# A change to a kernel

A Trainium2 kernel in raw Bass. Each change is traced through the code before it is run; then its result is given, and at the end why.

## The inputs

From the reference program:

~~~python
D_MODEL = 1024
BATCH = 1
SEQ = 512
DEPTH = 1
DEC_BATCH = 8
DEC_SEQ = 1
PAST_LEN = 4096
PAGE_SIZE = 128
MIX_WIDTH = D_MODEL
GM_WIDTH = MIX_WIDTH // 2
CV_WIDTH = MIX_WIDTH - GM_WIDTH
GM_HEADS = 4
GM_HEAD_DIM = GM_WIDTH // GM_HEADS
CHUNK = 128
CV_GROUPS = 4
CONV_WIDTH = 31
IN_COLS = 2 * GM_WIDTH + 2 * CV_WIDTH
N_MEM = 256
XA_HEADS = 4
XA_HEAD_DIM = D_MODEL // XA_HEADS
N_GROUPS = 4
EXPERTS_PER_GROUP = 8
TOP_K_IN_GROUP = 2
EXPERT_FF = D_MODEL // 4
EPS = 1e-6
kernel_name = "hymba_gmlp_conformer_memxattn_hmoe_step"
~~~

The reference program's inputs, by name, type and shape:

~~~text
x_prompt: float32 [1, 512, 1024]
x_sample: float32 [8, 1, 1024]
mem_prompt: float32 [1, 256, 1024]
cache_conv: float32 [1, 8, 30, 512]
cache_mem_k: float32 [1, 8, 256, 4, 256]
cache_mem_v: float32 [1, 8, 256, 4, 256]
norm_mix_g: float32 [1, 1024]
w_in: float32 [1, 1024, 2048]
gm_ln_g: float32 [1, 4, 128]
gm_ln_b: float32 [1, 4, 128]
gm_ws: float32 [1, 4, 128, 128]
gm_bs: float32 [1, 4, 128]
conv_w: float32 [1, 31, 512]
conv_b: float32 [1, 512]
cv_ln_g: float32 [1, 512]
cv_ln_b: float32 [1, 512]
w_out: float32 [1, 1024, 1024]
norm_mem_g: float32 [1, 1024]
norm_xa_g: float32 [1, 1024]
xa_wq: float32 [1, 1024, 1024]
xa_wk: float32 [1, 1024, 1024]
xa_wv: float32 [1, 1024, 1024]
xa_wo: float32 [1, 1024, 1024]
norm_ffn_g: float32 [1, 1024]
router_g: float32 [1, 1024, 4]
router_g_b: float32 [1, 4]
router_e: float32 [1, 1024, 4, 8]
router_e_b: float32 [1, 4, 8]
exp_w1: float32 [1, 4, 8, 1024, 256]
exp_w3: float32 [1, 4, 8, 1024, 256]
exp_w2: float32 [1, 4, 8, 256, 1024]
final_norm_g: float32 [1024]
~~~

## The kernel

This version passes the check below. Parts that the changes do not touch are left out, as marked.

~~~python
from contextlib import ExitStack
import numpy as np
import concourse.bass as bass
from concourse import mybir
F32 = mybir.dt.float32
F32R = mybir.dt.float32r
I32 = mybir.dt.int32
ALU = mybir.AluOpType
ACT = mybir.ActivationFunctionType
AX_X = mybir.AxisListType.X
P = 128
D = 1024
KT_D = D // P
SEQ = 512
NS = 8
T = SEQ + NS
HT = T // 2
TILES = [(0, P), (P, P), (2 * P, P), (3 * P, P), (SEQ, NS)]
NT = len(TILES)
GM = 512
HEADS = 4
TAPS = 31
PAST = TAPS - 1
MEM = 256
XH_DIM = 256
NG, NE = 4, 8
EXPERTS = NG * NE
FF = 256
EPS = 1e-6
# ... lines 30 to 36 stand in the diff
COLS = PAIRS + MORE_ITEMS // 2 + 2
KEY = 2048
RING = 5
EXPERT_BYTES = 3 * SLOT_BYTES
NOBODY = 1 << 20
SCALE = float(XH_DIM) ** -0.5
W_IN_COLS = [1024, 1536, 1280, 1792, 512, 768, 0, 256]
STREAM = ([("x", 0), ("x", 1)] + [("w_in", i) for i in range(8)] + [("mem", 0)]
          + [("wk", i) for i in range(4)] + [("wv", i) for i in range(4)] + [("w_out", i) for i in range(4)]
          + [("wq", i) for i in range(4)] + [("wo", 0), ("wo", 1)] + [("kc", i) for i in range(NS)]
          + [("vc", i) for i in range(NS)] + [("wo", 2), ("wo", 3)])
# ... lines 48 to 64 stand in the diff
ROWS_A = {"mix_g": 0, "mem_g": 8, "xa_g": 16, "ffn_g": 24, "conv_b": 32, "cv_g": 36, "cv_b": 40}
N_ROWS_A = 44
N_ROWS_B = TAPS * 4
def mm_after(n):
    kind, i = WEIGHTS[n]
    return MM_AT[(kind, 2 * i + 1)] + 1
def trunk_kernel(nc, a, outs):
    (y_prompt, y_sample, conv_prompt, conv_sample, gmv_prompt, gmv_sample, mem_k_out, mem_v_out) = outs
    x_rows = nc.dram_tensor("x_rows", (T, D), F32, kind="Internal").ap()
    y_rows = nc.dram_tensor("y_rows", (2 * T, D), F32, kind="Internal").ap()
    with ExitStack() as ctx:
        def sem(name):
            return ctx.enter_context(nc.semaphore(name))
# ... lines 78 to 84 left out
        def at(name, shape, dt, offset):
            return nc.alloc_sbuf_tensor_at(name, shape, dt, offset=offset)
        def sb(name, shape, dt=F32):
            return at(name, shape, dt, room(4 * int(np.prod(shape[1:]))))
        raw_at = [room(SLOT_BYTES) for _ in range(RAW)]
        extra_at = room(SLOT_BYTES)
# ... lines 91 to 94 left out
        ROW = 4 * T
        xh_at, xl_at, x_at, ch_at, cl_at = (room(8 * ROW) for _ in range(5))
# ... lines 97 to 99 left out
        cH = at("cH", [P, 8, T], F32R, ch_at)
        cL = at("cL", [P, 8, T], F32R, cl_at)
        glu_at = room(4 * 4 * (PAST + SEQ + NS))
        glu = at("glu", [P, 4, PAST + T], F32, glu_at)
        kT_at = room(SLOT_BYTES)
        v_at = room(SLOT_BYTES)
        kT = at("kT", [P, 8, MEM], F32, kT_at)
        vm = at("vm", [P, 2, D], F32, v_at)
        ident = sb("ident", [P, P])
        ones = sb("ones", [P, P])
# ... lines 110 to 116 left out
        cols_a = sb("cols_a", [P, N_ROWS_A])
        cols_b = sb("cols_b", [P, TAPS, 4])
        rstd = sb("rstd", [P, 2, HT])
        sumsq = sb("sumsq", [P, T])
        z_at = room(2 * ROW)
        zt = [at(f"zt{i}", [P, T], F32, z_at + i * ROW) for i in range(2)]
        s_at = room(2048 + 4 * 4 * NS * TAPS)
        v_s = at("v_s", [P, GM], F32, s_at)
        conv_s = at("conv_s", [P, 4, NS, TAPS], F32, s_at + 2048)
        stats = sb("stats", [P, NT, 4, 6])
        mv = sb("mv", [P, NT, 4, 2])
        ws00 = sb("ws00", [P, HEADS])
        vsT = sb("vsT", [P, HEADS, NS])
        m_ss = sb("m_ss", [P, 2])
# ... lines 131 to 137 left out
        ids = sb("ids", [P, COLS], I32)
        gids = sb("gids", [P, COLS], I32)
        rs_slot = sb("rs_slot", [P, COLS])
        rs_now = sb("rs_now", [P, 2])
        g_idx = sb("g_idx", [P, 2], I32)
        s_idx = sb("s_idx", [P, 2], I32)
        gk = sb("gk", [P, KT_D])
        more_of = sb("more_of", [P, MORE_ITEMS], I32)
# ... lines 146 to 154 stand in the diff
        ws_rows = at("ws_rows", [P, HEADS, P], F32, kT_at)
        cache_rows = at("cache_rows", [4 * PAST, 2, GM], F32, v_at)
        tail = at("tail", [PAST + NS, GM], F32, kT_at)
        v_raw = cHf[:, 0:4, :]
        v_tok = at("v_tok", [P, 4, GM], F32, ch_at + 4 * ROW)
        u_act = cLf[:, 0:4, :]
        conv = cLf[:, 4:8, :]
# ... lines 162 to 176 left out
        def route(name, shape, dt=F32):
# ... lines 178 to 229 left out
        ps = [ctx.enter_context(nc.psum_tensor(f"ps{i}", [P, 2, 512], F32)) for i in range(4)]
        mm = ps[0:2]
        tv = [ps[2][:, b, :] for b in range(2)]
        ta = [ps[3][:, b, :] for b in range(2)]
        landed = [sem(f"landed{i}") for i in range(RAW)]
        params_in = sem("params_in")
        consts_in = sem("consts_in")
        rows_in = sem("rows_in")
        pool_made = sem("pool_made")
# ... lines 239 to 241 left out
        mm_ready = sem("mm_ready")
        mm_used = sem("mm_used")
        tv_ready = sem("tv_ready")
        tv_used = sem("tv_used")
        ta_ready = sem("ta_ready")
        ta_used = sem("ta_used")
        own = sem("own")
        xh_ready = sem("xh_ready")
        xl_ready = sem("xl_ready")
        sq_ready = sem("sq_ready")
        sq_added = sem("sq_added")
        rs_root = sem("rs_root")
# ... lines 254 to 260 stand in the diff
        v_norm = sem("v_norm")
        v_ready = sem("v_ready")
        v_scaled = sem("v_scaled")
# ... lines 264 to 266 left out
        k_stored = [sem(f"k_stored{i}") for i in range(2)]
        tail_stored = sem("tail_stored")
        gmv_stored = sem("gmv_stored")
        vm_stored = sem("vm_stored")
        m_mean = sem("m_mean")
        m_root = sem("m_root")
# ... lines 273 to 281 stand in the diff
        v_half = sem("v_half")
        v_both = sem("v_both")
        v_added = sem("v_added")
# ... lines 285 to 333 left out
        y_out = [sem(f"y_out{i}") for i in range(NT)]
        y_saved = sem("y_saved")
# ... lines 336 to 342 stand in the diff
                  "wq": w2d["xa_wq"], "wo": w2d["xa_wo"]}
        w1 = a["exp_w1"][0].rearrange("g e (p k) f -> (g e) p (k f)", k=KT_D)
        w3 = a["exp_w3"][0].rearrange("g e (p k) f -> (g e) p (k f)", k=KT_D)
        w2 = a["exp_w2"][0].rearrange("g e (p k) f -> (g e) p (k f)", k=2)
        def vc_free(eng, s):
            eng.wait_ge(v_both, s + 1)
        block = ctx.enter_context(nc.Block())
        @block.sync
        def _(sp):
            def load(c):
                kind, i = STREAM[c]
                slot = raw[c % RAW]
                if c >= RAW:
# ... lines 356 to 362 left out
                    elif was == "kc":
                        sp.wait_ge(tv_used, TV_AT[f"qb{wi}1"] + 1)
# ... lines 365 to 368 left out
                if kind == "x":
                    src = a["x_prompt"][0].rearrange("(c t p) d -> c p t d", c=2, p=P)[i]
                elif kind == "mem":
                    src = a["mem_prompt"][0].rearrange("(t p) d -> p t d", p=P)
                elif kind in ("kc", "vc"):
                    src = a["cache_mem_k" if kind == "kc" else "cache_mem_v"][0, i].rearrange(
                        "(t p) h d -> p t (h d)", p=P)
                else:
# ... lines 377 to 383 stand in the diff
                    sp.dma_start(conv_sample[0, :, 0:PAST - 1, :], a["cache_conv"][0, :, 1:PAST, :]).then_inc(out_stored, 16)
                if c == 16:
# ... lines 386 to 392 stand in the diff
                if 17 <= c < 21:
                    h = c - 17
                    sp.wait_ge(mm_used, MM_AT[("wk", 2 * h + 1)] + 1)
                    sp.dma_start(mem_k_out[0, 0, :, h, :].rearrange("(t p) d -> p t d", p=P),
                                 zt[h % 2][:, 0:2 * XH_DIM].rearrange("p (t d) -> p t d", t=2)).then_inc(k_stored[h % 2], 16)
                if c == 24:
                    sp.wait_ge(mm_used, MM_AT[("wv", 7)] + 1)
                    sp.dma_start(mem_v_out[0, 0].rearrange("(t p) h d -> p t (h d)", p=P), vm[:]).then_inc(vm_stored, 16)
            def wait(s, value):
                sp.wait_ge(s, value)
                sp.sem_inc(sp_waits, 1)
            def load_gate_up(s, e):
                dst = w13[s][:].rearrange("p w k f -> p w (k f)")
                for n, src in enumerate((w1, w3)):
                    sp.dma_start(dst[:, n:n + 1, :], src[bass.ds(e, 1)].rearrange("o p f -> p o f")).then_inc(w13_in[s], 16)
# ... lines 408 to 446 left out
            rows = y_rows.rearrange("(t k) d -> t k d", k=2)
            for t, (t0, n) in enumerate(TILES):
                sp.dma_start(yr[t][0:n], rows[t0:t0 + n]).then_inc(yr_in[t], 16)
            for t, (t0, n) in enumerate(TILES):
                sp.wait_ge(y_out[t], 1)
                dst = y_prompt[0, t0:t0 + n, :] if t < 4 else y_sample[:, 0, :]
                sp.dma_start(dst, yo[t][0:n]).then_inc(y_saved, 16)
# ... lines 454 to 456 left out
            sp.wait_ge(gmv_stored, 32)
            sp.wait_ge(vm_stored, 16)
            for i in range(2):
                sp.wait_ge(k_stored[i], 32)
        @block.scalar
# ... lines 462 to 469 stand in the diff
            act.dma_start(cache_rows[:], a["cache_conv"][0].rearrange("(c s) k w -> (s k) c w", c=2)).then_inc(rows_in, 16)
            for dst, src in ((bs_all[:], a["gm_bs"]), (ln_g[:].rearrange("p (h c) -> p h c", h=HEADS), a["gm_ln_g"]),
                             (ln_b[:].rearrange("p (h c) -> p h c", h=HEADS), a["gm_ln_b"])):
                act.dma_start(dst, src[0:1].broadcast_to([P, HEADS, P])).then_inc(consts_in, 16)
            act.dma_start(ws00[:], a["gm_ws"][0:1, :, 0, 0].broadcast_to([P, HEADS]),
                          allow_slow_non_contiguous=True).then_inc(consts_in, 16)
            ta_n = [0]
            def take(name):
                assert TA_ORDER[ta_n[0]] == name
                ta_n[0] += 1
                act.wait_ge(ta_ready, ta_n[0])
                return ta[(ta_n[0] - 1) % 2]
            def split_h(n):
                slot = raw_in(act, WEIGHTS[n])
                if n >= 2:
                    act.wait_ge(mm_ready, mm_after(n - 2))
                act.activation(w_h[n % 2][:], slot[:], ACT.Copy).then_inc(h_ready, 1)
            def square(k, n0):
                if n0 + k >= 2:
# ... lines 489 to 495 stand in the diff
                act.activation(xT[:, 4:8, t0:t0 + n], src.rearrange("p (k t) -> p k t", k=4)[:, :, 0:n],
                               ACT.Copy).then_inc(ta_used, 1)
            split_h(0)
            act.wait_ge(tv_used, TV_AT[f"x{NT - 1}"] + 1)
            act.wait_ge(ta_used, NT)
            for k in range(8):
                act.activation(xH[:, k, :], xT[:, k, :], ACT.Copy,
                               scale=cols_a[:, ROWS_A["mix_g"] + k:ROWS_A["mix_g"] + k + 1]).then_inc(xh_ready, 1)
# ... lines 504 to 506 left out
            for n in range(8):
                if n >= 1:
                    split_h(n + 1)
                for m in (2 * n, 2 * n + 1):
# ... lines 511 to 514 left out
                    if m >= 8:
                        i = m - 8
                        act.wait_ge(mm_used, MM_AT[("w_in", m)] + 1)
                        dst = v_raw[:, i, :] if i < 4 else u_act[:, i - 4, :]
                        act.activation(dst, zt[i % 2][:], ACT.Gelu_apprx_tanh).then_inc(z_act, 1)
                    if m == 11:
                        src = take("tail")
                        act.activation(tail[:], src[0:PAST + NS, 0:GM], ACT.Copy).then_inc(ta_used, 1)
            act.wait_ge(v_mean, 1)
            act.activation(mv[:, :, :, 1], mv[:, :, :, 1], ACT.Sqrt).then_inc(v_root, 1)
            for i in range(4):
                act.wait_ge(tv_ready, TV_AT[f"mem{i}"] + 1)
                src = tv[TV_AT[f"mem{i}"] % 2].rearrange("p (k t) -> p k t", k=2)
                for kk in range(2):
                    k = 2 * i + kk
                    act.activation(xH[:, k, 0:MEM], src[:, kk, :], ACT.Copy,
                                   scale=cols_a[:, ROWS_A["mem_g"] + k:ROWS_A["mem_g"] + k + 1]).then_inc(xh_ready, 1)
            slot = raw_in(act, ("mem", 0))
            for t in range(2):
                if t:
                    act.wait_ge(mem_sq, 1)
                act.activation(mem_junk[:], slot[:, t * D:(t + 1) * D], ACT.Square,
# ... lines 537 to 560 stand in the diff
                split_h(n + 1)
                for k in (2 * (n - 16), 2 * (n - 16) + 1):
                    act.wait_ge(mm_used, MM_AT[("w_out", k)] + 1)
                    act.activation(xH[:, k, :], xT[:, k, :], ACT.Copy,
                                   scale=cols_a[:, ROWS_A["xa_g"] + k:ROWS_A["xa_g"] + k + 1]).then_inc(xh_ready, 1)
                    if k == 0:
# ... lines 567 to 573 stand in the diff
            for b in range(2):
                src = take(f"qs{b}")
                act.activation(q_s[:, 512 * b:512 * b + 512], src[0:NS, :], ACT.Copy).then_inc(ta_used, 1)
            for j in range(4 + 1):
                if j < 4:
                    act.wait_ge(p_max, j + 1)
                    if j >= 2:
                        act.wait_ge(ta_ready, TA_AT[f"pt{j - 2}1"] + 1)
# ... lines 582 to 586 left out
                    last.then_inc(mm_used, 1)
# ... lines 588 to 599 left out
            for s in range(NS):
                slot = raw_in(act, ("vc", s))
                if s >= 2:
                    act.wait_ge(v_added, s - 1)
                for h in range(HEADS):
                    c = slice(h * XH_DIM, (h + 1) * XH_DIM)
                    last = act.activation(v_part[s % 2][:, c], slot[:, c], ACT.Copy,
                                          scale=s_pT[:, 0, s * HEADS + h:s * HEADS + h + 1])
# ... lines 608 to 681 left out
        def _(dve):
            own_n = [0]
            def link(ins):
                own_n[0] += 1
                ins.then_inc(own, 1)
                dve.wait_ge(own, own_n[0])
            tv_n = [0]
            def take(name):
                assert TV_ORDER[tv_n[0]] == name, (name, TV_ORDER[tv_n[0]])
                tv_n[0] += 1
                dve.wait_ge(tv_ready, tv_n[0])
                return tv[(tv_n[0] - 1) % 2]
            def split_l(n):
                dve.wait_ge(h_ready, n + 1)
                slot = raw_in(dve, WEIGHTS[n])
                if n >= 2:
                    dve.wait_ge(mm_ready, mm_after(n - 2))
                dve.tensor_tensor(w_l[n % 2][:], slot[:], w_h[n % 2][:].bitcast(F32), ALU.subtract).then_inc(l_ready, 1)
            def mm_take(key):
                m = MM_AT[key]
                dve.wait_ge(mm_ready, m + 1)
# ... lines 703 to 710 stand in the diff
            dve.memset(ones[:], 1.0).then_inc(dve_made, 1)
            dve.memset(mv[:], 1.0).then_inc(dve_made, 1)
            dve.memset(rs5[:], 1.0).then_inc(dve_made, 1)
            for j, (t0, n) in enumerate(TILES):
                if j == NT - 1:
                    src = take("cols_a")
                    dve.tensor_copy(cols_a[:], src[:, 0:N_ROWS_A]).then_inc(tv_used, 1)
                    src = take("cols_b")
                    dve.tensor_copy(cols_b[:].rearrange("p k i -> p (k i)"), src[:, 0:N_ROWS_B]).then_inc(tv_used, 1)
# ... lines 720 to 722 left out
            dve.memset(glu[:, :, 0:PAST], 0.0).then_inc(dve_made, 1)
            split_l(0)
            dve.wait_ge(tv_used, TV_AT[f"x{NT - 1}"] + 1)
            dve.wait_ge(ta_used, NT)
            def moving_l(k, n_h, row):
                dve.wait_ge(xh_ready, n_h)
                g = ROWS_A[row] + k
                dve.scalar_tensor_tensor(xL[:, k, :], xT[:, k, :], cols_a[:, g:g + 1], xH[:, k, :].bitcast(F32),
                                         ALU.mult, ALU.subtract).then_inc(xl_ready, 1)
            for k in range(8):
# ... lines 733 to 758 stand in the diff
                dve.tensor_tensor(glu[:, g, PAST:PAST + T], glu[:, g, PAST:PAST + T], zt[g % 2][:],
                                  ALU.mult).then_inc(glu_ready, 1)
            LINEAR, GATES = (0, 1, 4, 5), (2, 3, 6, 7)
            for n in range(8):
                if n >= 1:
                    split_l(n + 1)
                for m in (2 * n, 2 * n + 1):
                    src = mm_take(("w_in", m))[:, :, 0:HT]
                    if m in LINEAR:
                        if m == 0:
                            dve.wait_ge(dve_made, 4)
                        dst = glu[:, LINEAR.index(m), PAST:PAST + T]
                    else:
                        c = GATES.index(m) if m in GATES else m - 4
                        if 2 <= c < 6:
                            dve.wait_ge(glu_ready, c - 1)
                        if c >= 6:
                            dve.wait_ge(z_act, c - 1)
                        dst = zt[c % 2][:]
                    dve.tensor_tensor(dst.rearrange("p (b t) -> p b t", b=2), src, rstd[:], ALU.mult).then_inc(mm_used, 1)
                    if m - 1 in GATES:
                        gate(GATES.index(m - 1))
                    if m == 1:
                        src = take("ws")
                        dve.wait_ge(consts_in, 16 * 4)
                        dve.tensor_copy(wsT[:].rearrange("p h i -> p (h i)"), src).then_inc(tv_used, 1)
                        for c in range(2):
# ... lines 786 to 793 stand in the diff
                            src = take(f"v{j}")[0:n_t]
                            dve.tensor_copy(v_tok[:, j, :] if j < 4 else v_s[0:n_t], src)
                            for h in range(HEADS):
                                last = dve.bn_stats(stats[0:n_t, j, h, :], src[:, h * P:(h + 1) * P])
                            last.then_inc(tv_used, 1)
                            dve.wait_ge(tv_used, TV_AT[f"v{j}"] + 1)
                            for h in range(HEADS):
                                last = dve.bn_aggr(mv[0:n_t, j, h, :], stats[0:n_t, j, h, :])
                            link(last)
            dve.tensor_scalar(mv[:, :, :, 1], mv[:, :, :, 1], EPS, None, ALU.add).then_inc(v_mean, 1)
            for i in range(4):
                src = take(f"mem{i}").rearrange("p (k t) -> p k t", k=2)
                for kk in range(2):
                    k = 2 * i + kk
                    dve.wait_ge(xh_ready, 8 + 2 * i + 2)
# ... lines 809 to 813 left out
            link(dve.reciprocal(mv[:, :, :, 1], mv[:, :, :, 1]))
            for j, (t0, n_t) in enumerate(TILES):
                for h in range(HEADS):
                    row = (v_tok[:, j, :] if j < 4 else v_s[0:n_t])[:, h * P:(h + 1) * P]
                    last = dve.tensor_scalar(row, row, mv[0:n_t, j, h, 0:1], mv[0:n_t, j, h, 1:2], ALU.subtract, ALU.mult)
                last.then_inc(v_norm, 1)
# ... lines 820 to 826 stand in the diff
                    dve.wait_ge(tail_stored, 32)
                dve.tensor_copy(kT[:, 2 * h:2 * h + 2, :], src.rearrange("p (k t) -> p k t", k=2)).then_inc(tv_used, 1)
            def gated_mix(h):
                src = take(f"mix{h}")
                bias = bs_all[:, h:h + 1, :].broadcast_to([P, 4, P])
                tmp = sumsq[:, 0:SEQ]
                dve.tensor_tensor(tmp.rearrange("p (c t) -> p c t", c=4), src.rearrange("p (c t) -> p c t", c=4),
                                  bias, ALU.add).then_inc(tv_used, 1)
                dve.wait_ge(tv_used, TV_AT[f"mix{h}"] + 1)
# ... lines 836 to 860 stand in the diff
                        last = dve.tensor_scalar(vsT[:, h, :], src[:, h * NS:(h + 1) * NS], ws00[:, h:h + 1],
                                                 bs_all[:, h, 0:1], ALU.mult, ALU.add)
                    last.then_inc(tv_used, 1)
# ... lines 864 to 892 stand in the diff
                    src = mm_take(("w_out", k))[:, :, 0:HT]
                    xk = xT[:, k, :].rearrange("p (b t) -> p b t", b=2)
                    dve.tensor_tensor(xk, src, xk, ALU.add).then_inc(mm_used, 1)
# ... lines 896 to 902 stand in the diff
            dve.tensor_tensor(router[:], router[:], fg, ALU.mult).then_inc(rg_ready, 1)
            for n in range(20, 24):
                split_l(n + 1)
                for k in (2 * (n - 20), 2 * (n - 20) + 1):
                    src = mm_take(("wq", k))[:, :, 0:HT]
                    dve.tensor_tensor(qT[:, k, :].rearrange("p (b t) -> p b t", b=2), src, rstd[:], ALU.mult).then_inc(mm_used, 1)
# ... lines 909 to 913 left out
            def score_norm(j):
                dve.wait_ge(mm_used, MM_AT[("score", j)] + 1)
# ... lines 916 to 1167 left out
        def _(pe):
            tv_n, ta_n = [0], [0]
            def open_tv(name):
                assert TV_ORDER[tv_n[0]] == name, (name, TV_ORDER[tv_n[0]])
                if tv_n[0] >= 2:
                    pe.wait_ge(tv_used, tv_n[0] - 1)
                tv_n[0] += 1
                return tv[(tv_n[0] - 1) % 2]
            def open_ta(name):
                assert TA_ORDER[ta_n[0]] == name, (name, TA_ORDER[ta_n[0]])
                if ta_n[0] >= 2:
                    pe.wait_ge(ta_used, ta_n[0] - 1)
                ta_n[0] += 1
                return ta[(ta_n[0] - 1) % 2]
            def open_mm(key):
                m = MM_AT[key]
                if m >= 2:
                    pe.wait_ge(mm_used, m - 1)
                return mm[m % 2]
            def turn(out, src, n=P):
                return pe.transpose(out, src, ident[0:n, 0:n])
# ... lines 1189 to 1192 left out
            def project(kind, i, mH, mL, ready=None):
                key = (kind, i // 2)
# ... lines 1195 to 1199 left out
                c = slice((i % 2) * P, (i % 2 + 1) * P)
                for k in range(8):
                    if ready:
                        ready(k)
                    for b in range(2):
                        tok = slice(b * HT, (b + 1) * HT)
                        last = three(out[:, b, 0:HT], wh[:, k, c], wl[:, k, c], mH[:, k, tok], mL[:, k, tok],
# ... lines 1207 to 1215 stand in the diff
            for j, (t0, n) in enumerate(TILES):
                if j == NT - 1:
                    pe.wait_ge(params_in, 16 * 9)
                    out = open_tv("cols_a")
                    turn(out[:, 0:N_ROWS_A], rows_a[:], N_ROWS_A).then_inc(tv_ready, 1)
                    out = open_tv("cols_b")
                    turn(out[:, 0:N_ROWS_B], rows_b[:], N_ROWS_B).then_inc(tv_ready, 1)
# ... lines 1223 to 1229 left out
            for m in range(16):
# ... lines 1231 to 1250 left out
                if m >= 12:
                    if m == 12:
                        pe.wait_ge(z_act, 8)
                    for j in ((0, 1), (2, 3), (4,), ())[m - 12]:
                        t0, n = TILES[j]
                        out = open_tv(f"v{j}")
                        for i in range(4):
                            last = turn(out[0:n, i * P:(i + 1) * P], v_raw[:, i, t0:t0 + n])
                        last.then_inc(tv_ready, 1)
            slot = raw_in(pe, ("mem", 0))
            for i in range(4):
                out = open_tv(f"mem{i}")
                for kk in range(2):
                    for t in range(2):
# ... lines 1265 to 1276 stand in the diff
                    for t in range(2):
# ... lines 1278 to 1283 stand in the diff
                wh = w_h[n % 2][:].rearrange("p (k c) -> p k c", k=8)
                wl = w_l[n % 2][:].rearrange("p (k c) -> p k c", k=8)
                for t in range(2):
                    m = 2 * (n - 8) + t
                    out = open_mm(("wk", m) if n < 12 else ("wv", m - 8))
                    for k in range(8):
                        last = three(out[:, 0, 0:MEM], xH[:, k, t * P:(t + 1) * P], xL[:, k, t * P:(t + 1) * P],
                                     wh[:, k, :], wl[:, k, :], k == 0, k == 7)
                    last.then_inc(mm_ready, 1)
                if n == 8:
                    pe.wait_ge(v_ready, NT)
                    out = open_tv("vs")
                    for h in range(HEADS):
                        last = turn(out[:, h * NS:(h + 1) * NS], v_s[0:NS, h * P:(h + 1) * P], NS)
                    last.then_inc(tv_ready, 1)
                    for h in range(HEADS):
                        out = open_tv(f"mix{h}")
                        for c in range(4):
# ... lines 1302 to 1327 stand in the diff
                for k in range(4):
                    last = turn(out[0:NS, k * P:(k + 1) * P], qT[:, 4 * b + k, SEQ:T])
                last.then_inc(ta_ready, 1)
            def scores(j):
                out = open_mm(("score", j))
# ... lines 1333 to 1337 left out
                last.then_inc(mm_ready, 1)
# ... lines 1339 to 1384 left out
            for s in range(NS):
                pe.wait_ge(v_both, s + 1)
                first = pe.matmul(out0[0:NS, :], one_col[:, s, :], v_part[s % 2][:, 0:512], start=s == 0, stop=s == NS - 1)
# ... lines 1388 to 1511 left out
        def _(pool):
# ... lines 1513 to 1529 left out
            def add_squares(n):
                for k in range(8):
                    pool.wait_ge(sq_ready, 8 * n + k + 1)
                    if k == 0:
                        ins = pool.tensor_copy(sumsq[:], zt[0][:])
                    else:
                        pool.wait_ge(sq_added, 8 * n + k)
                        ins = pool.tensor_tensor(sumsq[:], sumsq[:], zt[k % 2][:], ALU.add)
                    ins.then_inc(sq_added, 1)
            add_squares(0)
            pool.wait_ge(consts_in, 16 * 4)
            for j, (_, n) in enumerate(TILES):
                row = v_tok[:, j, :] if j < 4 else v_s[0:n]
                pool.wait_ge(v_norm, j + 1)
# ... lines 1544 to 1550 stand in the diff
                               pattern=[[-1, NS], [0, P]], channel_multiplier=1).then_inc(pick_made, 1)
            add_squares(1)
            pool.wait_ge(ta_ready, TA_AT["pt31"] + 1)
# ... lines 1554 to 1628 left out
~~~

## The check

Each version is built for the chip and then run in the instruction-level simulator with its race detector on. The run must end, and the outputs must be finite and agree with the reference within bounds. A version can fail by a data race, a semaphore race, a deadlock, NaN or inf, wrong values, a read of memory that it has not written, or a refusal by the build. The simulator fills memory that was never written with NaN and refuses most reads of bytes that still belong to an earlier tile.

## Change 1, to the kernel above

~~~diff
--- before.py
+++ after.py
@@ -30,7 +30,7 @@
 CHUNK = 2048
 SLOT_BYTES = 4 * CHUNK
 RAW = 4
-CONV_N = 4 * TAPS
+BAND = 32
 CAP = P // 2
 PAIRS = EXPERTS // 2
 MORE_ITEMS = 2 * T // CAP
@@ -48,17 +48,17 @@
 AT = {key: c for c, key in enumerate(STREAM)}
 WEIGHTS = [key for key in STREAM if key[0][0] == "w"]
 W_AT = {key: n for n, key in enumerate(WEIGHTS)}
-MM_ORDER = ([("w_in", i) for i in range(16)] + [("wk", i) for i in range(8)] + [("wv", i) for i in range(8)]
+MM_ORDER = ([("w_in", i) for i in range(16)] + [("conv", 0), ("conv", 1)] + [("wk", i) for i in range(8)] + [("wv", i) for i in range(8)]
             + [("w_out", i) for i in range(8)] + [("wq", i) for i in range(8)] + [("score", i) for i in range(4)]
             + [("pv", i) for i in range(4)] + [("wo", i) for i in range(8)])
 MM_AT = {key: m for m, key in enumerate(MM_ORDER)}
 TV_ORDER = ([f"x{j}" for j in range(NT - 1)] + ["cols_a", "cols_b", f"x{NT - 1}"] + ["rs0", "rs1", "ws", "cc0", "cc1"]
-            + [f"v{j}" for j in range(NT)] + [f"mem{i}" for i in range(4)] + ["vs"] + [f"mix{h}" for h in range(4)]
-            + [f"kt{h}" for h in range(4)] + [f"cf{j}" for j in range(NT)] + ["rs2", "rs3"]
+            + [f"v{j}" for j in range(NT)] + [f"mem{i}" for i in range(4)] + ["cs", "vs"] + [f"mix{h}" for h in range(4)]
+            + ["lm0", "lm1", "kt0", "lv0", "lv1", "kt1", "kt2", "kt3"] + ["rs2", "rs3"]
             + [f"qb{s}{b}" for s in range(NS) for b in range(2)] + ["ss", "sp", "or0", "or1", "so", "lg0", "lg1", "r2",
                                                              "lg", "pos", "list"])
 TV_AT = {key: v for v, key in enumerate(TV_ORDER)}
-TA_ORDER = ([f"x{j}" for j in range(NT)] + ["tail"] + [f"cb{j}" for j in range(NT)] + ["qs0", "qs1"]
+TA_ORDER = ([f"x{j}" for j in range(NT)] + ["tail"] + ["qs0", "qs1"]
             + [f"pt{j}{b}" for j in range(4) for b in range(2)]
             + [f"t{j}{b}" for j in range(NT) for b in range(2)])
 TA_AT = {key: a for a, key in enumerate(TA_ORDER)}
@@ -146,9 +146,13 @@
         wgt = sb("wgt", [P, 2, NT])
         more = sb("more", [P, 1], I32)
         one_junk = sb("one_junk", [NS, 1])
+        band = sb("band", [P, BAND])
+        cs = sb("cs", [P, 4, NS])
         fin_ss = sb("fin_ss", [P, NT])
         cHf = at("cHf", [P, 8, T], F32, ch_at)
         cLf = at("cLf", [P, 8, T], F32, cl_at)
+        dw = [at(f"dw{i}", [P, 2, TAPS, BAND], F32, o) for i, o in enumerate((extra_at, v_at))]
+        conv_sq = at("conv_sq", [P, 4, T], F32, ch_at + 4 * ROW)
         rows_a = at("rows_a", [N_ROWS_A, P], F32, glu_at)
         rows_b = at("rows_b", [N_ROWS_B, P], F32, glu_at + 512)
         xs_rows = at("xs_rows", [NS, D], F32, cl_at)
@@ -254,7 +258,11 @@
         rs_ready = sem("rs_ready")
         z_act = sem("z_act")
         glu_ready = sem("glu_ready")
-        conv_v = sem("conv_v")
+        dw_ready = sem("dw_ready")
+        conv_out = sem("conv_out")
+        conv_dif = sem("conv_dif")
+        sq_made = sem("sq_made")
+        conv_norm = sem("conv_norm")
         convs_done = sem("convs_done")
         v_mean = sem("v_mean")
         v_root = sem("v_root")
@@ -273,9 +281,6 @@
         masked = sem("masked")
         pick_made = sem("pick_made")
         route_made = sem("route_made")
-        c_mean = sem("c_mean")
-        c_root = sem("c_root")
-        cn_ready = sem("cn_ready")
         p_max = sem("p_max")
         p_exp = sem("p_exp")
         p_ready = sem("p_ready")
@@ -336,7 +341,8 @@
         fg_in = sem("fg_in")
         def raw_in(eng, key):
             c = AT[key]
-            eng.wait_ge(landed[c % RAW], 16 * (c // RAW + 1))
+            loads = sum(5 if STREAM[i][0] == "w_out" else 1 for i in range(c % RAW, c + 1, RAW))
+            eng.wait_ge(landed[c % RAW], 16 * loads)
             return raw[c % RAW]
         w2d = {k: a[k][0] for k in ("w_in", "w_out", "xa_wq", "xa_wk", "xa_wv", "xa_wo")}
         SOURCE = {"w_in": w2d["w_in"], "wk": w2d["xa_wk"], "wv": w2d["xa_wv"], "w_out": w2d["w_out"],
@@ -377,7 +383,14 @@
                     col = W_IN_COLS[i] if kind == "w_in" else 256 * i
                     src = SOURCE[kind][:, col:col + 256].rearrange("(k p) n -> p k n", p=P)
                 w = src.shape[2]
-                sp.dma_start(slot[:].rearrange("p (t w) -> p t w", w=w), src).then_inc(landed[c % RAW], 16)
+                dst = slot[:].rearrange("p (t w) -> p t w", w=w)
+                if kind == "w_out":
+                    sp.dma_start(dst[:, 0:4, :], src[:, 0:4, :]).then_inc(landed[c % RAW], 16)
+                    for g in range(4):
+                        rows = SOURCE[kind][GM + g * P:GM + (g + 1) * P, col:col + 256].rearrange("(r q) n -> q r n", q=BAND)
+                        sp.dma_start(dst[g * BAND:(g + 1) * BAND, 4:8, :], rows).then_inc(landed[c % RAW], 16)
+                else:
+                    sp.dma_start(dst, src).then_inc(landed[c % RAW], 16)
             for c in range(len(STREAM)):
                 load(c)
                 if c == 1:
@@ -386,7 +399,7 @@
                     sp.wait_ge(ta_used, TA_AT["tail"] + 1)
                     sp.dma_start(conv_prompt[0, 0], tail[0:PAST, :]).then_inc(tail_stored, 16)
                     sp.dma_start(conv_sample[0, :, PAST - 1, :], tail[PAST:PAST + NS, :]).then_inc(tail_stored, 16)
-                if c == 18:
+                if c == 16:
                     sp.wait_ge(v_ready, NT)
                     sp.dma_start(gmv_prompt[0, 0], v_tok[:, 3, :]).then_inc(gmv_stored, 16)
                     sp.dma_start(gmv_sample[0, :, 0, :], v_s[0:NS, :]).then_inc(gmv_stored, 16)
@@ -462,8 +475,13 @@
         def _(act):
             for name, key in (("mix_g", "norm_mix_g"), ("mem_g", "norm_mem_g"), ("xa_g", "norm_xa_g"),
                               ("ffn_g", "norm_ffn_g"), ("conv_b", "conv_b"), ("cv_g", "cv_ln_g"), ("cv_b", "cv_ln_b")):
-                src = a[key][0].rearrange("(r p) -> r p", p=P)
-                act.dma_start(rows_a[ROWS_A[name]:ROWS_A[name] + src.shape[0], :], src).then_inc(params_in, 16)
+                if key in ("conv_b", "cv_ln_g", "cv_ln_b"):
+                    src = a[key][0].rearrange("(c r q) -> r c q", c=4, r=4)
+                    dst = rows_a[ROWS_A[name]:ROWS_A[name] + 4, :].rearrange("r (c q) -> r c q", c=4)
+                else:
+                    src = a[key][0].rearrange("(r p) -> r p", p=P)
+                    dst = rows_a[ROWS_A[name]:ROWS_A[name] + src.shape[0], :]
+                act.dma_start(dst, src).then_inc(params_in, 16)
             act.dma_start(rows_b[:], a["conv_w"][0].rearrange("k (i p) -> (k i) p", p=P)).then_inc(params_in, 16)
             act.dma_start(xs_rows[:], a["x_sample"][:, 0, :]).then_inc(params_in, 16)
             act.dma_start(ws_rows[:], a["gm_ws"][0].rearrange("h i j -> i h j")).then_inc(rows_in, 16)
@@ -489,7 +507,7 @@
                     act.wait_ge(sq_added, n0 + k - 1)
                 act.activation(zt[k % 2][:], xT[:, k, :], ACT.Square).then_inc(sq_ready, 1)
             def root(n):
-                act.wait_ge(tv_used, TV_AT[f"rs{2 * n + 1}"] + 1)
+                act.wait_ge(tv_used, TV_AT[("rs1", "lv1", "rs3")[n]] + 1)
                 act.activation(rstd[:], rstd[:], ACT.Sqrt).then_inc(rs_root, 1)
             for j, (t0, n) in enumerate(TILES):
                 src = take(f"x{j}")
@@ -537,24 +555,49 @@
                                accum_out=m_ss[:, t:t + 1]).then_inc(mem_sq, 1)
             act.wait_ge(m_mean, 1)
             act.activation(m_ss[:], m_ss[:], ACT.Sqrt).then_inc(m_root, 1)
+            def column(name, r):
+                return cols_a[:, ROWS_A[name] + r:ROWS_A[name] + r + 1]
+            for r in range(4):
+                act.wait_ge(mm_ready, MM_AT[("conv", r // 2)] + 1)
+                ins = act.activation(conv[:, r, 0:SEQ], mm[MM_AT[("conv", r // 2)] % 2][:, r % 2, :], ACT.Identity,
+                                     bias=column("conv_b", r))
+                ins.then_inc(conv_out, 1)
+                if r % 2:
+                    act.wait_ge(conv_out, r + 1)
+                    act.sem_inc(mm_used, 1)
+            act.wait_ge(m_mean, 2)
             for n in range(8, 16):
                 split_h(n + 1)
                 if n == 9:
                     for h in range(4):
                         act.wait_ge(a_ready, h + 1)
                         act.activation(cH[:, h, :], cLf[:, h, :], ACT.Copy).then_inc(xh_ready, 1)
-            act.wait_ge(c_mean, 1)
-            act.activation(mv[:, :, 0, 1], mv[:, :, 0, 1], ACT.Sqrt).then_inc(c_root, 1)
-            for j, (t0, n) in enumerate(TILES):
-                src = take(f"cb{j}")
-                for i in range(4):
-                    last = act.activation(conv[:, i, t0:t0 + n], src[:, i * P:i * P + n], ACT.Silu,
-                                          scale=cols_a[:, ROWS_A["cv_g"] + i:ROWS_A["cv_g"] + i + 1],
-                                          bias=cols_a[:, ROWS_A["cv_b"] + i:ROWS_A["cv_b"] + i + 1])
-                last.then_inc(ta_used, 1)
-            act.wait_ge(ta_used, TA_AT[f"cb{NT - 1}"] + 1)
-            for i in range(4):
-                act.activation(cH[:, 4 + i, :], conv[:, i, :], ACT.Copy).then_inc(xh_ready, 1)
+                    act.wait_ge(conv_dif, 2)
+                    act.wait_ge(gmv_stored, 32)
+                    act.activation(conv_sq[:], conv[:], ACT.Square).then_inc(sq_made, 1)
+                if n == 10:
+                    root(1)
+                if n == 11:
+                    act.wait_ge(conv_norm, 1)
+                    for r in range(4):
+                        act.activation(conv[:, r, :], conv[:, r, :], ACT.Silu, scale=column("cv_g", r),
+                                       bias=column("cv_b", r)).then_inc(conv_out, 1)
+                    for r in range(4):
+                        act.wait_ge(conv_out, 4 + r + 1)
+                        act.activation(cH[:, 4 + r, :], conv[:, r, :], ACT.Copy).then_inc(xh_ready, 1)
+                for t in range(2):
+                    m = 2 * (n - 8) + t
+                    h = (n - 8) % 4
+                    key = ("wk", m) if n < 12 else ("wv", m - 8)
+                    act.wait_ge(mm_ready, MM_AT[key] + 1)
+                    if n < 12:
+                        if h >= 2 and t == 0:
+                            act.wait_ge(k_stored[h % 2], 16)
+                            act.wait_ge(tv_ready, TV_AT[f"kt{h - 2}"] + 1)
+                        dst = zt[h % 2][:, t * XH_DIM:(t + 1) * XH_DIM]
+                    else:
+                        dst = vm[:, t, h * XH_DIM:(h + 1) * XH_DIM]
+                    act.activation(dst, mm[MM_AT[key] % 2][:, 0, 0:MEM], ACT.Copy, scale=m_ss[:, t:t + 1]).then_inc(mm_used, 1)
             act.dma_start(router[:, :, 0:NG], a["router_g"][0].rearrange("(k p) g -> p k g", p=P)).then_inc(r_w_in, 16)
             act.dma_start(router[:, :, NG:], a["router_e"][0].rearrange("(k p) g e -> p k (g e)", p=P)).then_inc(r_w_in, 16)
             for n in range(16, 20):
@@ -567,7 +610,7 @@
                         for i in range(2):
                             act.wait_ge(k_stored[i], 32)
                     square(k, 8)
-            root(1)
+            root(2)
             for n in range(20, 24):
                 split_h(n + 1)
             split_h(25)
@@ -703,8 +746,8 @@
                 return mm[m % 2]
             def mean(n):
                 for b in range(2):
-                    src = take(f"rs{2 * n + b}")
-                    dve.tensor_scalar(rstd[:, b, :], src[:, 0:HT], 1.0 / D, EPS, ALU.mult, ALU.add).then_inc(tv_used, 1)
+                    src = take((f"rs{b}", f"lv{b}", f"rs{2 + b}")[n])
+                    dve.tensor_scalar(rstd[:, b, :], src[:, 0:HT], 1.0 / (D, GM, D)[n], EPS, ALU.mult, ALU.add).then_inc(tv_used, 1)
                 dve.wait_ge(rs_root, n + 1)
                 dve.reciprocal(rstd[:], rstd[:]).then_inc(rs_ready, 1)
                 dve.wait_ge(rs_ready, n + 1)
@@ -733,26 +776,19 @@
                 moving_l(k, k + 1, "mix_g")
             split_l(1)
             mean(0)
-            def taps(first, last):
-                for n in range(first, min(last, CONV_N)):
-                    i, k = n // TAPS, n % TAPS
-                    w = cols_b[:, k, i:i + 1]
-                    src = glu[:, i, k:k + SEQ]
-                    if k == 0:
-                        dve.wait_ge(glu_ready, i + 1)
-                        b = ROWS_A["conv_b"] + i
-                        ins = dve.tensor_scalar(conv[:, i, 0:SEQ], src, w, cols_a[:, b:b + 1], ALU.mult, ALU.add)
-                    else:
-                        dve.wait_ge(conv_v, n)
-                        ins = dve.scalar_tensor_tensor(conv[:, i, 0:SEQ], src, w, conv[:, i, 0:SEQ], ALU.mult, ALU.add)
-                    ins.then_inc(conv_v, 1)
+            def tap_weights(i):
+                if i == 0:
+                    dve.wait_ge(pool_made, 2)
+                    link(dve.tensor_reduce(band[:], ident[:].rearrange("p (c m) -> p m c", c=4), AX_X, ALU.add))
+                one = band[:].rearrange("p (o m) -> p o m", o=1).broadcast_to([P, TAPS, BAND])
+                w = cols_b[:, :, i:i + 1].broadcast_to([P, TAPS, BAND])
+                dve.tensor_tensor(dw[i // 2][:, i % 2], one, w, ALU.mult).then_inc(dw_ready, 1)
             def samples_conv(i):
                 w = cols_b[:, :, i].rearrange("p (o k) -> p o k", o=1).broadcast_to([P, NS, TAPS])
+                dve.wait_ge(glu_ready, i + 1)
                 link(dve.tensor_copy(conv_s[:, i, :, PAST], glu[:, i, PAST + SEQ:PAST + T]))
                 link(dve.tensor_tensor(conv_s[:, i], conv_s[:, i], w, ALU.mult))
-                link(dve.tensor_reduce(conv[:, i, SEQ:T], conv_s[:, i], AX_X, ALU.add))
-                b = ROWS_A["conv_b"] + i
-                dve.tensor_scalar(conv[:, i, SEQ:T], conv[:, i, SEQ:T], cols_a[:, b:b + 1], None, ALU.add).then_inc(convs_done, 1)
+                dve.tensor_reduce(cs[:, i, :], conv_s[:, i], AX_X, ALU.add).then_inc(convs_done, 1)
             def gate(g):
                 dve.wait_ge(z_act, g + 1)
                 dve.wait_ge(mm_used, MM_AT[("w_in", LINEAR[g])] + 1)
@@ -786,8 +822,10 @@
                             src = take(f"cc{c}")
                             dve.tensor_copy(conv_s[:, :, 4 * c:4 * c + 4, 0:PAST],
                                             src[:, 0:16 * PAST].rearrange("p (i s k) -> p i s k", i=4, s=4)).then_inc(tv_used, 1)
-                    if m >= 4:
-                        taps(5 * (m - 4), 5 * (m - 3))
+                    if 4 <= m < 8:
+                        tap_weights(m - 4)
+                    if 8 <= m < 12:
+                        samples_conv(m - 8)
                     if m >= 12:
                         for j in ((0, 1), (2, 3), (4,), ())[m - 12]:
                             t0, n_t = TILES[j]
@@ -820,7 +858,7 @@
             dve.wait_ge(mem_sq, 2)
             dve.tensor_scalar(m_ss[:], m_ss[:], 1.0 / D, EPS, ALU.mult, ALU.add).then_inc(m_mean, 1)
             dve.wait_ge(m_root, 1)
-            link(dve.reciprocal(m_ss[:], m_ss[:]))
+            dve.reciprocal(m_ss[:], m_ss[:]).then_inc(m_mean, 1)
             def keys_in(h):
                 src = take(f"kt{h}")
                 if h == 0:
@@ -836,25 +874,14 @@
                 dve.wait_ge(z_act, 8 + h + 1)
                 link(dve.tensor_tensor(u_act[:, h, 0:SEQ], u_act[:, h, 0:SEQ], tmp, ALU.mult))
                 dve.tensor_tensor(u_act[:, h, SEQ:T], u_act[:, h, SEQ:T], vsT[:, h, :], ALU.mult).then_inc(a_ready, 1)
+            def over_rows(x):
+                return x.rearrange("p (o t) -> p o t", o=1).broadcast_to([P, 4, HT])
+            src = take("cs")[:, 0:4 * NS].rearrange("p (r s) -> p r s", r=4)
+            b = ROWS_A["conv_b"]
+            bias = cols_a[:, b:b + 4].rearrange("p (r o) -> p r o", o=1).broadcast_to([P, 4, NS])
+            dve.tensor_tensor(conv[:, :, SEQ:T], src, bias, ALU.add).then_inc(tv_used, 1)
             for n in range(8, 16):
                 split_l(n + 1)
-                for t in range(2):
-                    m = 2 * (n - 8) + t
-                    if n < 12:
-                        h = n - 8
-                        src = mm_take(("wk", m))
-                        if h >= 2 and t == 0:
-                            dve.wait_ge(k_stored[h % 2], 16)
-                            dve.wait_ge(tv_ready, TV_AT[f"kt{h - 2}"] + 1)
-                        dst = zt[h % 2][:, t * XH_DIM:(t + 1) * XH_DIM]
-                    else:
-                        src = mm_take(("wv", m - 8))
-                        h = n - 12
-                        dst = vm[:, t, h * XH_DIM:(h + 1) * XH_DIM]
-                    dve.tensor_scalar(dst, src[:, 0, 0:MEM], m_ss[:, t:t + 1], None, ALU.mult).then_inc(mm_used, 1)
-                    taps(60 + 4 * m, 64 + 4 * m)
-                    if m < 4:
-                        samples_conv(m)
                 if n == 8:
                     src = take("vs")
                     for h in range(HEADS):
@@ -864,29 +891,26 @@
                     dve.wait_ge(tv_used, TV_AT["vs"] + 1)
                     for h in range(HEADS):
                         gated_mix(h)
+                    for b in range(2):
+                        src = take(f"lm{b}")
+                        part = conv[:, :, b * HT:(b + 1) * HT]
+                        dve.scalar_tensor_tensor(part, over_rows(src[:, 0:HT]), -1.0 / GM, part, ALU.mult, ALU.add).then_inc(tv_used, 1)
+                        dve.sem_inc(conv_dif, 1)
                 if n == 9:
                     for h in range(HEADS):
                         dve.wait_ge(xh_ready, 16 + h + 1)
                         dve.tensor_tensor(cL[:, h, :], cLf[:, h, :], cH[:, h, :].bitcast(F32), ALU.subtract).then_inc(xl_ready, 1)
                 if 9 <= n < 13:
                     keys_in(n - 9)
-            dve.wait_ge(gmv_stored, 32)
-            for j, (t0, n_t) in enumerate(TILES):
-                src = take(f"cf{j}")[0:n_t]
-                dve.tensor_copy(v_tok[:, j, :] if j < 4 else v_s[0:n_t], src)
-                dve.bn_stats(stats[0:n_t, j, 0, :], src).then_inc(tv_used, 1)
-                dve.wait_ge(tv_used, TV_AT[f"cf{j}"] + 1)
-                link(dve.bn_aggr(mv[0:n_t, j, 0, :], stats[0:n_t, j, 0, :]))
-            dve.tensor_scalar(mv[:, :, 0, 1], mv[:, :, 0, 1], EPS, None, ALU.add).then_inc(c_mean, 1)
-            dve.wait_ge(c_root, 1)
-            link(dve.reciprocal(mv[:, :, 0, 1], mv[:, :, 0, 1]))
-            for j, (t0, n_t) in enumerate(TILES):
-                row = v_tok[:, j, :] if j < 4 else v_s[0:n_t]
-                dve.tensor_scalar(row, row, mv[0:n_t, j, 0, 0:1], mv[0:n_t, j, 0, 1:2], ALU.subtract,
-                                  ALU.mult).then_inc(cn_ready, 1)
-            for i in range(4):
-                dve.wait_ge(xh_ready, 20 + i + 1)
-                dve.tensor_tensor(cL[:, 4 + i, :], conv[:, i, :], cH[:, 4 + i, :].bitcast(F32), ALU.subtract).then_inc(xl_ready, 1)
+                if n == 9:
+                    mean(1)
+                    whole = rstd[:].rearrange("p b t -> p (b t)").rearrange("p (o t) -> p o t", o=1).broadcast_to([P, 4, T])
+                    dve.tensor_tensor(conv[:], conv[:], whole, ALU.mult).then_inc(conv_norm, 1)
+                if n == 12:
+                    for i in range(4):
+                        dve.wait_ge(xh_ready, 20 + i + 1)
+                        dve.tensor_tensor(cL[:, 4 + i, :], conv[:, i, :], cH[:, 4 + i, :].bitcast(F32), ALU.subtract).then_inc(xl_ready, 1)
+            dve.wait_ge(mm_used, MM_AT[("w_out", 0)])
             for n in range(16, 20):
                 split_l(n + 1)
                 for k in (2 * (n - 16), 2 * (n - 16) + 1):
@@ -896,7 +920,7 @@
                     if k:
                         moving_l(k - 1, 24 + k, "xa_g")
             moving_l(7, 32, "xa_g")
-            mean(1)
+            mean(2)
             dve.wait_ge(r_w_in, 32)
             fg = cols_a[:, ROWS_A["ffn_g"]:ROWS_A["ffn_g"] + 8].rearrange("p (k o) -> p k o", o=1).broadcast_to(
                 [P, 8, NG + EXPERTS])
@@ -1207,9 +1231,9 @@
                                      k == 0, k == 7)
                 last.then_inc(mm_ready, 1)
             def sums(n):
-                pe.wait_ge(sq_added, 8 * (n + 1))
+                pe.wait_ge(sq_added, 8 * (1 if n == 0 else 2))
                 for b in range(2):
-                    out = open_tv(f"rs{2 * n + b}")
+                    out = open_tv(f"rs{n + b}")
                     pe.matmul(out[:, 0:HT], ones[:], sumsq[:, b * HT:(b + 1) * HT], start=True, stop=True).then_inc(tv_ready, 1)
             pe.wait_ge(pool_made, 2)
             pe.wait_ge(dve_made, 1)
@@ -1265,12 +1289,32 @@
                         c = t * D + (2 * i + kk) * P
                         last = turn(out[:, (2 * kk + t) * P:(2 * kk + t + 1) * P], slot[:, c:c + P])
                 last.then_inc(tv_ready, 1)
-            def conv_rows(j):
-                t0, n = TILES[j]
-                out = open_tv(f"cf{j}")
-                for i in range(4):
-                    last = turn(out[0:n, i * P:(i + 1) * P], conv[:, i, t0:t0 + n])
+            def conv_taps():
+                out = [open_mm(("conv", g)) for g in range(2)]
+                pe.wait_ge(glu_ready, 4)
+                pe.wait_ge(dw_ready, 4)
+                for k in range(TAPS):
+                    for r in range(4):
+                        rows = slice(r * BAND, (r + 1) * BAND)
+                        for c in range(4):
+                            last = pe.matmul(out[r // 2][c * BAND:(c + 1) * BAND, r % 2, :], dw[c // 2][rows, c % 2, k, :],
+                                             glu[rows, c, k:k + SEQ], start=k == 0, stop=k == TAPS - 1)
+                        if k == TAPS - 1 and r % 2:
+                            last.then_inc(mm_ready, 1)
+                pe.wait_ge(convs_done, 4)
+                o = open_tv("cs")
+                for r in range(4):
+                    for c in range(4):
+                        last = pe.matmul(o[c * BAND:(c + 1) * BAND, r * NS:(r + 1) * NS],
+                                         ident[:, r * BAND:(r + 1) * BAND], cs[:, c, :],
+                                         start=True, stop=True)
                 last.then_inc(tv_ready, 1)
+            def channel_sums(name, of):
+                for b in range(2):
+                    o = open_tv(f"{name}{b}")
+                    for r in range(4):
+                        last = pe.matmul(o[:, 0:HT], ones[:], of[:, r, b * HT:(b + 1) * HT], start=r == 0, stop=r == 3)
+                    last.then_inc(tv_ready, 1)
             def keys_turned(h):
                 out = open_tv(f"kt{h}")
                 for kk in range(2):
@@ -1278,6 +1322,7 @@
                         c = t * XH_DIM + kk * P
                         last = turn(out[:, (2 * kk + t) * P:(2 * kk + t + 1) * P], zt[h % 2][:, c:c + P])
                 last.then_inc(tv_ready, 1)
+            conv_taps()
             pe.wait_ge(tv_used, TV_AT["mem3"] + 1)
             for n in range(8, 16):
                 pe.wait_ge(l_ready, n + 1)
@@ -1302,26 +1347,21 @@
                             last = pe.matmul(out[:, c * P:(c + 1) * P], v_tok[:, c, h * P:(h + 1) * P], wsT[:, h, :],
                                              start=True, stop=True)
                         last.then_inc(tv_ready, 1)
+                    pe.wait_ge(conv_out, 4)
+                    pe.wait_ge(tv_used, TV_AT["cs"] + 1)
+                    channel_sums("lm", conv)
                 if 9 <= n < 13:
                     pe.wait_ge(mm_used, MM_AT[("wk", 2 * (n - 9) + 1)] + 1)
                     keys_turned(n - 9)
-            pe.wait_ge(conv_v, CONV_N)
-            pe.wait_ge(convs_done, 4)
-            for j in range(NT):
-                conv_rows(j)
-            for j, (t0, n) in enumerate(TILES):
-                pe.wait_ge(cn_ready, j + 1)
-                out = open_ta(f"cb{j}")
-                row = v_tok[:, j, :] if j < 4 else v_s[0:n]
-                for i in range(4):
-                    last = turn(out[:, i * P:i * P + n], row[:, i * P:(i + 1) * P], n)
-                last.then_inc(ta_ready, 1)
+                if n == 9:
+                    pe.wait_ge(sq_made, 1)
+                    channel_sums("lv", conv_sq)
             for k in range(8):
                 project("w_out", k, cH, cL, (lambda kk: pe.wait_ge(xl_ready, 8 + kk + 1)) if k == 0 else None)
             for k in range(8):
                 project("wq", k, xH, xL, (lambda kk: pe.wait_ge(xl_ready, 16 + kk + 1)) if k == 0 else None)
                 if k == 1:
-                    sums(1)
+                    sums(2)
             pe.wait_ge(mm_used, MM_AT[("wq", 7)] + 1)
             for b in range(2):
                 out = open_ta(f"qs{b}")
@@ -1544,7 +1584,8 @@
                 pool.tensor_tensor(row, row, ln_g[0:n], ALU.mult).then_inc(v_scaled, 1)
                 pool.wait_ge(v_scaled, j + 1)
                 pool.tensor_tensor(row, row, ln_b[0:n], ALU.add).then_inc(v_ready, 1)
-            pool.wait_ge(ta_ready, TA_AT[f"cb{NT - 1}"] + 1)
+            pool.wait_ge(tv_ready, TV_AT["vs"] + 1)
+            pool.wait_ge(gmv_stored, 32)
             pool.memset(pick[:], 0.0).then_inc(pick_made, 1)
             pool.wait_ge(pick_made, 1)
             pool.affine_select(out=pick[:], in_=pick[:], compare_op=ALU.not_equal, fill=1.0, base=0,
~~~

### Trace

1. The hunks in order.
 - Constants: `CONV_N` is replaced by `BAND = 32`.
 - Orders: `("conv",0)` and `("conv",1)` enter MM_ORDER at 16 and 17. TV gains `cs`, `lm0/1`, `lv0/1` and loses the `cf` entries; TA loses the `cb` entries.
 - Buffers: `band`, `cs`, `dw` (at `extra_at` and `v_at`), `conv_sq` (at `ch_at + 4*ROW`).
 - Semaphores: `dw_ready, conv_out, conv_dif, sq_made, conv_norm`.
 - Loads: `raw_in` counts 5 per w_out, w_out is loaded in five DMAs, and the gmv stores move to c == 16.
 - ScalarE: permuted parameter rows, conv evacuation with bias, square, root(1), Silu, wk/wv evacuation.
 - VectorE: tap weights, sample taps, mean subtraction, `mean(1)`, normalising.
 - TensorE: `conv_taps`, `channel_sums`.
 - Pool: `pick` waits on `vs` and `gmv_stored`.

2. Layout. `band[p,m]` sums `ident[p, c*32+m]` over c, so it is 1 where p%32 == m. The matmul on rows r*32.. writes partitions c*32+m, giving channel c*128+r*32+m at `[c*32+m, r]`. Parameters use `"(c r q) -> r c q"`, and w_out rows `GM+g*P..` are split `(r q)` into `dst[g*32+q, 4+r]`. The `cs` matmul picks `ident[:, r*32:(r+1)*32]`, so output partition c*32+m holds `cs[r*32+m, c]`. All four agree.

3. PSUM in `conv_taps`. Could different row tiles meet in one bank and quadrant? Row tile r writes `out[r // 2][..., r % 2, :]`. Each half is 512 fp32, one bank, so each r owns a bank. Within it c picks the quadrant, and `start=k == 0` clears only that bank × quadrant. The Trainium skill's PSUM page says two TensorE writes collide when different row tiles share a bank, and none do here. At k=30 the r=1 and r=3 increments sit on their last matmuls, and matmuls complete in program order, so ScalarE reads finished banks.

4. Sizes. `dw` is 2*31*32*4 = 7936 bytes, below 8192. `dw1` overlays `cache_rows`, last read for `cc1`, which VectorE takes at m=1; `tap_weights(2)` runs at m=6. `vm` is written at n≥12, after ScalarE has waited on `mm_ready` for conv. The other users of `extra_at` lie in omitted lines, so nothing is claimed there.

5. `mm_used` has two writers. The 16 w_in increments come from VectorE, and `open_mm(("conv",1))` needs mm_used ≥ 16 before any conv matmul. ScalarE waits `conv_out` to r+1 and only then does `sem_inc(mm_used, 1)`, giving 18, then 16 more for wk/wv, reaching 34. VectorE resumes after `dve.wait_ge(mm_used, MM_AT[("w_out", 0)])`, which is 34. The increments are ordered.

6. Landed counts. `raw_in` sums 5 for each w_out among `range(c % RAW, c + 1, RAW)`, so a w_out slot is read only after all five DMAs. Earlier slots still count 1 each.

7. Deadlock on the gmv store? ScalarE at n=9 waits `gmv_stored` 32, issued after load(16). Load 16 reuses the slot of c=12, wk1, which is weight 9. `split_h(9)` and `split_l(9)` run at n=8, so it is free. `v_ready` comes from Pool before that. VectorE at n=9 then waits in `mean(1)` for `rs_root` 2; ScalarE gives it at n=10 after `split_h(11)`, which needs wk3. PE forms wk3 from `split_l(9)`, already issued. No cycle appears.

8. TV order. PE issues cs, vs, mix, lm0, lm1, then kt0, lv0, lv1 at n=9, then kt1. VectorE takes cs, vs, mix, lm, then `keys_in(0)`, `mean(1)`, `keys_in(1)`. The orders match TV_ORDER.

9. Writers of `conv` before `lm`: ScalarE fills 0:SEQ (`conv_out` 4) and VectorE fills SEQ:T (`tv_used` of cs). PE waits for both. While VectorE rewrites half b=0, PE reads half b=1 for lm1; these are disjoint columns.

10. Mean subtraction to square. VectorE does `dve.scalar_tensor_tensor(part, ...).then_inc(tv_used, 1)` and then `dve.sem_inc(conv_dif, 1)`, for b = 0 and 1. ScalarE does `act.wait_ge(conv_dif, 2)`, a `gmv_stored` wait, then `act.activation(conv_sq[:], conv[:], ACT.Square)`. Does conv_dif = 2 mean both writes have landed? The increment is a separate instruction with no wait between it and the producer. The Trainium skill on PSUM says an increment on a sequencer-only instruction can fire while the prior engine instruction is in flight; an increment attached to the producer, or one on a drain, signals completion. The attached increment here goes to `tv_used`.

11. Could another wait of ScalarE cover b=1? At n=9 it has `split_h(10)` (`mm_ready` for wk1, issued on PE before lm), `a_ready` 4 (before lm on VectorE), `conv_dif`, and `gmv_stored` (from `v_ready`). None follows the `tv_used` increment of lm1. For b=0, the second VectorE operation first waits on `tv_ready` of lm1, which also does not depend on lm0's completion: `open_tv("lm1")` needs only mix3's release. So the write of `conv[:, :, HT:T]`, 4 × 260 elements per partition, and possibly the first half too, is unordered with the Square's read. By contrast, step 5's `act.sem_inc` is preceded by a wait on its own completion.

12. Later users of the same bytes. PE's `open_tv("lv0")` waits for tv_used through lm1, so VectorE's own later rescale is ordered. ScalarE's Silu follows `conv_norm`. Only the Square is exposed.

13. `conv_sq` over `v_tok`: the mix matmuls precede lm on PE, and the store is covered by `gmv_stored` 32. Writing `cH[:, 4 + r]` over `conv_sq` follows `conv_norm`, hence lv. Both hold.

14. Weighing. Layout, banks, counts and progress hold on the printed lines. The fault is the detached `conv_dif` increment: ScalarE may square `conv` while VectorE is still writing it, and no wait orders them. A race detector should flag that on any schedule, before values are compared. The forecast is a data race on `conv`.

Verdict before the run: it fails with a data race (chance of passing: 10 in 100).

### Result

The version failed with a data race.

~~~text
RaceCondition: Single-core race (core 0)
READ(cLf_107) without proper synchronization with prior op WRITE(cLf_107) which is DVE instruction #167, but this READ is only synchronized with DVE instructions through #166.
Prior Instruction I-1668 : DVE TensorScalarPtr wait:S[tv_ready]>=28 out=[dt.float32@cLf_107_set+2080:[[4160, 128], [520, 4], [1, 260]]] in=[dt.float32@ps2_set+512:[[1024, 128], [0, 4], [1, 260]], -0.001953125, dt.float32@cLf_107_set+2080:[[4160, 128], [520, 4], [1, 260]]] op0=AluOpType.mult reverse0=False op1=AluOpType.add reverse1=False apply_transpose=False is_tensor_scalar_addr=False is_scalar_tensor_tensor=True is_tensor_tensor_scan=False negate_second_output=False  update:S[tv_used]++1
Current Instruction I-739 : ACT Activation wait:S[gmv_stored]>=32 out=[dt.float32@conv_sq_110_set:[[2080, 128], [1, 2080]]] in=[dt.float32@cLf_107_set+2080:[[4160, 128], [1, 2080]], 0, 1, 0] func=ActivationFunctionType.Square  update:S[sq_made]++1
~~~

## Trying a fix

Steps 10 and 11 found this. READ I-739 is the Square; WRITE I-1668, DVE #167, is the lm0 subtraction (`tv_ready` 28), unfinished when `conv_dif` counts. Each detached `dve.sem_inc(conv_dif, 1)` needs a preceding wait on its own `tv_used` count, covering lm0 and lm1.

~~~diff
--- before.py
+++ after.py
@@ -896,4 +896,5 @@
                         part = conv[:, :, b * HT:(b + 1) * HT]
                         dve.scalar_tensor_tensor(part, over_rows(src[:, 0:HT]), -1.0 / GM, part, ALU.mult, ALU.add).then_inc(tv_used, 1)
+                        dve.wait_ge(tv_used, TV_AT[f"lm{b}"] + 1)
                         dve.sem_inc(conv_dif, 1)
                 if n == 9:
~~~

Each increment of `conv_dif` now follows the completion of its subtraction, so both halves have landed before the Square reads `conv`. The wait needs only VectorE's own earlier instruction, so it adds no cycle, and no count changes. The other detached increment, on `mm_used`, already follows a wait on `conv_out`. The remaining risk is a second fault behind this race, likely in the overlays or waits of the left-out lines. Chance of passing: 77 in 100.

The patched version passed the check.

The run confirms that both subtractions have landed before the Square, and no second fault showed; it was not run on a chip. The patch cures the fault and keeps the change. VectorE now waits for the `lm0` subtraction to complete before it issues that of `lm1`. "Unfinished" says more than the message, which shows only that nothing orders the Square after that write. "Needs" is too strong: a ScalarE wait on `tv_used` through `lm1` would also do. "The other detached increment" overlooks `sp.sem_inc(sp_waits, 1)`, which also follows a wait.

## Why change 1 failed

The rule is the one that step 10 takes from the Trainium skill's PSUM page: a semaphore increment standing alone does not show that the engine instruction before it has completed. Before the change, the handoff of the convolution's statistics to ScalarE was protected by `.then_inc(c_mean, 1)`, attached to the producer itself. By that rule a chip could square stale values (not run).

The trace in hindsight. The forecast was right. Steps 10 and 11 decided it: the detached `sem_inc`, then the search of ScalarE's other waits, none of which follows the completion of the two writes.

Recounted: `dw` is 7936 bytes, `mm_used` goes 16, 18, 34, `open_tv("lm1")` needs `tv_used` 27, the release of `mix3`, and `open_tv("lv0")` needs 29, through `lm1`.

Step 11 left the first half at "possibly the first half too"; the message names exactly that half. Step 4 left the other users of `extra_at` open, and step 7's freeing of the load slot rests partly on left-out lines. The patched version clears both as far as the simulator checks.

To carry over. When a change signals another engine with a separate semaphore increment after a compute instruction, check that the increment is attached to the producer or sits on a drain, that a wait covering the producer's completion or an explicit drain stands between them, or that another wait of the reader covers the producer's completion.
